# A change to a kernel

A Trainium2 kernel in Tile. Each change is traced through the code before it is run; then its result is given, and at the end why.

## The inputs

From the reference program:

~~~python
D_MODEL = 1024
BATCH = 1
SEQ = 512
DEPTH = 4
DEC_BATCH = 1
DEC_SEQ = 64
PAST_LEN = 256
CHUNK = 64
N_MIXERS = 3
N_A = (DEPTH + 2) // 3
N_B = (DEPTH + 1) // 3
N_C = DEPTH // 3
NORM_EPS = 1e-6
NEG_INF = -1e30
A_HEADS = 8
A_HEAD_DIM = D_MODEL // A_HEADS
A_WIDTH = A_HEADS * A_HEAD_DIM
A_BAND_CHUNKS = 9
A_REACH = (A_BAND_CHUNKS - 1) * CHUNK
A_REL_CLIP = 128
B_HEADS = 16
B_KV_HEADS = 4
B_HEAD_DIM = D_MODEL // B_HEADS
B_GROUP = B_HEADS // B_KV_HEADS
B_WIDTH = B_HEADS * B_HEAD_DIM
B_KV_WIDTH = B_KV_HEADS * B_HEAD_DIM
B_WINDOW = 128
B_BAND_CHUNKS = B_WINDOW // CHUNK + 1
B_REACH = B_WINDOW
C_HEADS = 16
C_NOPE = 64
C_ROPE = 32
C_QK = C_NOPE + C_ROPE
C_V = 64
C_Q_LORA = 512
C_KV_LORA = 256
C_WIDTH = C_HEADS * C_V
C_QBLOCK = 128
ROPE_THETA = 10000.0
kernel_name = 'hybrid_stream_encoder_step'
~~~

The reference program's inputs, by name, type and shape:

~~~text
x_prompt: float32 [1, 512, 1024]
x_sample: float32 [1, 64, 1024]
cache_a_k: float32 [2, 1, 256, 8, 128]
cache_a_v: float32 [2, 1, 256, 8, 128]
cache_b_k: float32 [1, 1, 128, 4, 64]
cache_b_v: float32 [1, 1, 128, 4, 64]
cache_c_kv: float32 [1, 1, 256, 256]
cache_c_kr: float32 [1, 1, 256, 32]
a_norm: float32 [2, 1024]
a_w_in: float32 [2, 1024, 4096]
a_q_norm: float32 [2, 128]
a_k_norm: float32 [2, 128]
a_rel_bias: float32 [2, 8, 257]
a_w_out: float32 [2, 1024, 1024]
b_norm: float32 [1, 1024]
b_w_in: float32 [1, 1024, 2560]
b_q_norm: float32 [1, 64]
b_k_norm: float32 [1, 64]
b_sinks: float32 [1, 16]
b_w_out: float32 [1, 1024, 1024]
c_norm: float32 [1, 1024]
c_w_in: float32 [1, 1024, 1824]
c_q_a_norm: float32 [1, 512]
c_w_qb: float32 [1, 512, 1536]
c_kv_a_norm: float32 [1, 256]
c_w_kvb: float32 [1, 256, 2048]
c_q_norm: float32 [1, 96]
c_k_norm: float32 [1, 96]
c_w_out: float32 [1, 1024, 1024]
~~~

## The kernel

This version passes the check below. Parts that the changes do not touch are left out, as marked.

~~~python
from contextlib import ExitStack
import numpy as np
import concourse.bass as bass
import concourse.tile as tile
from concourse import mybir
from concourse._compat import with_exitstack
F32 = mybir.dt.float32
F32R = mybir.dt.float32r
BF16 = mybir.dt.bfloat16
I32 = mybir.dt.int32
AF = mybir.ActivationFunctionType
ALU = mybir.AluOpType
AX = mybir.AxisListType.X
PSUM = bass.MemoryType.PSUM
D = 1024
KD = 8
SEQ = 512
DEC = 64
TOK = SEQ + DEC
PAST = 256
EPS = 1e-6
NEG = -1e30
TT = [(0, 128), (128, 128), (256, 128), (384, 128), (512, 64)]
HALF = TOK // 2
WT = 2 * TOK + DEC
MAGIC = float(0x5F3759DF)
@with_exitstack
def encoder_step(ctx: ExitStack, tc: tile.TileContext, I, O):
    nc = tc.nc
    V, S, G, PE = nc.vector, nc.scalar, nc.gpsimd, nc.tensor
    ld = nc.sync.dma_start
    const = ctx.enter_context(tc.tile_pool(name="const", bufs=1))
    big = ctx.enter_context(tc.tile_pool(name="big", bufs=2))
    wp = ctx.enter_context(tc.tile_pool(name="wp", bufs=9))
    work = ctx.enter_context(tc.tile_pool(name="work", bufs=2))
    tiny = ctx.enter_context(tc.tile_pool(name="tiny", bufs=6))
    ps = ctx.enter_context(tc.tile_pool(name="ps", bufs=2, space=PSUM))
    def sb(n, tag, bufs=None, dt=F32, pool=work):
        return pool.tile([128, n], dt, tag=tag, name=tag, bufs=bufs)
    def ps_mm():
        return ps.tile([128, 512], F32, tag="mm", name="mm", bufs=3)
    def ps_s():
        return ps.tile([128, 512], F32, tag="s", name="s", bufs=2)
    def ps_t():
        return ps.tile([128, 512], F32, tag="t", name="t", bufs=2)
    def ps_o():
        return ps.tile([128, 512], F32, tag="o", name="o", bufs=1)
    def v3(ap, n):
        return ap.rearrange("p (a b) -> p a b", b=n)
    def v4(ap, m, n):
        return ap.rearrange("p (a b c) -> p a b c", b=m, c=n)
    def bc(ap, *shape):
        return ap.to_broadcast(list(shape))
    ident = sb(128, "ident", pool=const)
# ... lines 55 to 60 left out
    def load_x(pool, src):
        x.clear()
        for t, (t0, tn) in enumerate(TT):
            xt = sb(D, f"x{t}", pool=pool)
            ld(xt[:tn], src[t0 : t0 + tn, :])
            x.append(xt)
    def col(src, n, tag, parts=128):
        c = sb(n, tag, pool=const)
        ld(c[:parts], src)
        return c
    def rstd(ss, tn, n, inv, eng=None):
        E = eng or V
        v = sb(n, "nv", pool=tiny)[:tn]
        y = sb(n, "ny", pool=tiny)[:tn]
        a = sb(n, "na", pool=tiny)[:tn]
        if isinstance(inv, list):
            for lo, hi, f in inv:
                E.tensor_scalar(out=v[:, lo:hi], in0=ss[:, lo:hi], scalar1=f, scalar2=EPS, op0=ALU.mult, op1=ALU.add)
        else:
            E.tensor_scalar(out=v, in0=ss, scalar1=inv, scalar2=EPS, op0=ALU.mult, op1=ALU.add)
        E.tensor_scalar(out=y.bitcast(I32), in0=v.bitcast(I32), scalar1=-0.5, scalar2=MAGIC, op0=ALU.mult, op1=ALU.add)
        for _ in range(3):
            E.tensor_tensor(out=a, in0=y, in1=y, op=ALU.mult)
            E.scalar_tensor_tensor(out=a, in0=a, scalar=-0.5, in1=v, op0=ALU.mult, op1=ALU.mult)
            E.scalar_tensor_tensor(out=y, in0=a, scalar=1.5, in1=y, op0=ALU.add, op1=ALU.mult)
        return y
    def split(h, l, src, eng=None):
        S.activation(h, src, AF.Copy)
        (eng or G).tensor_tensor(out=l, in0=src, in1=h.bitcast(F32), op=ALU.subtract)
    def load_w(srcs, n):
        w = sb(512, "ws", 3, pool=wp)
        c = 0
        for s in srcs:
            m = s.shape[-1]
            ld(w[:, c : c + m], s)
            c += m
        h = sb(512, "wh", dt=F32R, pool=wp)
        l = sb(512, "wl", dt=F32R, pool=wp)
        split(h[:, :n], l[:, :n], w[:, :n])
        return h, l
    def load_chunk(w, cols, kn=KD):
        n = sum(c[1] for c in cols)
        return [load_w([w[128 * k : 128 * k + 128, c0 : c0 + cn] for c0, cn in cols], n) for k in range(kn)]
    def lo_at(t0, nh):
        return nh if t0 == nh - DEC else nh + DEC + t0
    def mm_tok(xT, nh, t0, tn, pieces, n):
        p = ps_mm()
        last = len(pieces) - 1
        if tn == 128:
            out = p[:, :n]
            for i, (h, l) in enumerate(pieces):
                xh = xT[:, i, t0 : t0 + tn]
                xl = xT[:, i, nh + DEC + t0 : nh + DEC + t0 + tn]
                PE.matmul(out, xh, h[:, :n], start=(i == 0), stop=False)
                PE.matmul(out, xh, l[:, :n], start=False, stop=False)
                PE.matmul(out, xl, h[:, :n], start=False, stop=(i == last))
            return out
        out = p[:, :n]
        for i, (h, l) in enumerate(pieces):
            xs = xT[:, i, nh - DEC : nh + DEC]
            PE.matmul(out, xs, h[:, :n], start=(i == 0), stop=False)
            PE.matmul(out, xs, l[:, :n], start=False, stop=(i == last))
        lo = sb(512, "lo", 1)[:64, :n]
        S.activation(lo, out[64:128], AF.Copy)
        V.tensor_tensor(out=lo, in0=out[0:64], in1=lo, op=ALU.add)
        return lo
    def tr(out, in_, rows, perm=None):
        PE.transpose(out, in_, (perm or ident)[:rows, :rows])
    def hl_evac(dst_h, dst_l, src, gcol, n, tn):
        tmp = v3(sb(512, "hl", 2)[:, : n * 128], 128)[:, :, :tn]
        V.tensor_tensor(out=tmp, in0=src, in1=bc(gcol.unsqueeze(2), 128, n, tn), op=ALU.mult)
        split(dst_h, dst_l, tmp)
    def norm(t, gcol, xT):
        t0, tn = TT[t]
        ss = sb(1, "nss", pool=tiny)[:tn]
        junk = sb(D, "sq", 2, dt=BF16)[:tn]
        S.activation(junk, x[t][:tn], AF.Square, accum_out=ss)
        r = rstd(ss, tn, 1, 1.0 / D)
        for hf in range(2):
            xs = sb(512, "qs", 2)[:tn]
            V.tensor_scalar(out=xs, in0=x[t][:tn, hf * 512 : hf * 512 + 512], scalar1=r, scalar2=None, op0=ALU.mult)
            pt = v3(ps_t(), 128)
            for j in range(4):
                tr(pt[:, j, :tn], xs[:, j * 128 : j * 128 + 128], tn)
            k0 = hf * 4
            l0 = lo_at(t0, TOK)
            hl_evac(xT[:, k0 : k0 + 4, t0 : t0 + tn], xT[:, k0 : k0 + 4, l0 : l0 + tn], pt[:, :, :tn],
                    gcol[:, k0 : k0 + 4], 4, tn)
            if tn == DEC:
                V.tensor_copy(xT[:, k0 : k0 + 4, 2 * TOK : WT], xT[:, k0 : k0 + 4, TOK : TOK + DEC].bitcast(F32))
    def big_xT():
        return v3(big.tile([128, KD * WT], F32R, tag="T", name="T"), WT)
    def gates(xT, w, c0, ogs, done=None):
        pieces = load_chunk(w, [(c0, 128 * len(ogs))])
        for m, og in enumerate(ogs):
            for hf in range(2):
                cs = slice(hf * HALF, hf * HALF + HALF)
                ls = slice(TOK + DEC + cs.start, TOK + DEC + cs.stop)
                p = ps_mm()[:, :HALF]
                for k, (h, l) in enumerate(pieces):
                    wh = h[:, m * 128 : m * 128 + 128]
                    wl = l[:, m * 128 : m * 128 + 128]
                    PE.matmul(p, wh, xT[:, k, cs], start=(k == 0), stop=False)
                    PE.matmul(p, wh, xT[:, k, ls], start=False, stop=False)
                    PE.matmul(p, wl, xT[:, k, cs], start=False, stop=(k == KD - 1))
                th = sb(512, "sq", 2)[:, :HALF]
                S.activation(th, p, AF.Tanh, scale=0.5)
                g = th if done else og[:, cs]
                V.scalar_tensor_tensor(out=g, in0=th, scalar=1.0, in1=p, op0=ALU.add, op1=ALU.mult)
                if done:
                    G.tensor_tensor(out=og[:, cs], in0=og[:, cs], in1=g, op=ALU.mult)
            if done:
                done(m)
    def split_o(oT, b, src):
        S.activation(oT[:, b, :TOK], src, AF.Copy)
        for a, c in ((0, SEQ), (SEQ, TOK)):
            l0 = lo_at(a, TOK)
            G.tensor_tensor(out=oT[:, b, l0 : l0 + c - a], in0=src[:, a:c], in1=oT[:, b, a:c].bitcast(F32), op=ALU.subtract)
    def out_proj(w, oT, after):
        for nh in range(2):
            pieces = load_chunk(w, [(nh * 512, 512)])
            for t, (t0, tn) in enumerate(TT):
                p = mm_tok(oT, TOK, t0, tn, pieces, 512)
                xs = x[t][:tn, nh * 512 : nh * 512 + 512]
                V.tensor_tensor(out=xs, in0=p, in1=xs, op=ALU.add)
                after(t, nh)
    def o_evac(dst, o_ps, has_gate=False):
        if has_gate:
            V.scalar_tensor_tensor(out=dst, in0=o_ps, scalar=0.5, in1=dst, op0=ALU.mult, op1=ALU.mult)
        else:
            S.activation(dst, o_ps, AF.Copy, scale=0.5)
    def layer_a(li, xT):
        w = I["a_w_in"][li]
        with tc.tile_pool(name=f"la{li}", bufs=1, reuse_waits="tile") as lp:
# ... lines 195 to 199 left out
            def v_chunk(c):
                vt = v3(sb(5 * 512, "v", 1, pool=lp), 512)
                pieces = load_chunk(w, [(2048 + c * 512, 512)])
                for t, (t0, tn) in enumerate(TT):
                    p = mm_tok(xT, TOK, t0, tn, pieces, 512)
                    S.activation(vt[:tn, t, :], p, AF.Copy)
                    ld(O["av"][li, t0 : t0 + tn, c * 512 : c * 512 + 512], vt[:tn, t, :])
                return vt
            def qk_chunk(pr):
                pieces = load_chunk(w, [(pr * 256, 256), (1024 + pr * 256, 256)])
                qk = v3(sb(4 * TOK, "qk", 2, pool=lp), TOK)
                for t, (t0, tn) in enumerate(TT):
                    p = mm_tok(xT, TOK, t0, tn, pieces, 512)
                    sq = sb(512, "sq", 2)[:tn]
                    S.activation(sq, p, AF.Square)
                    ss = sb(4, "nss", pool=tiny)[:tn]
                    V.tensor_reduce(out=ss, in_=v3(sq, 128), axis=AX, op=ALU.add)
                    r = rstd(ss, tn, 4, 1.0 / 128)
                    qs = sb(512, "qs", 2)[:tn]
# ... lines 219 to 227 left out
            def softmax_tail(e, tot, rows):
                ri = sb(1, "ri", pool=tiny)[:rows]
                V.reciprocal(ri, tot)
                V.tensor_scalar(out=e, in0=e, scalar1=ri, scalar2=None, op0=ALU.mult)
            def attn_pair(pr, qk, vt):
# ... lines 233 to 235 left out
                R = I["a_rel"]
# ... lines 237 to 247 left out
                        sn = sb(512, "ex", 3)[:, :nk]
# ... lines 249 to 277 left out
                sn = sb(512, "ex", 3)[:, :320]
# ... lines 279 to 298 left out
                return tmps
            def gpair(pr, ogs):
                gates(xT, w, 3072 + 256 * pr, ogs, lambda m: split_o(oT, 2 * pr + m, ogs[m]))
            vt = v_chunk(0)
# ... lines 303 to 316 left out
    def layer_b(xT):
        w = I["b_w_in"][0]
        with tc.tile_pool(name="lb", bufs=1, reuse_waits="tile") as lp:
# ... lines 320 to 336 left out
            kT = v3(sb(4 * TOK, "kT", pool=lp), TOK)
# ... lines 338 to 346 left out
                sq = sb(512, "sq", 2)[:tn, :256]
                S.activation(sq, p[:, :256], AF.Square)
                S.activation(vt[:tn, t, :], p[:, 256:], AF.Copy)
                ss = sb(4, "nss", pool=tiny)[:tn]
                V.tensor_reduce(out=ss, in_=v3(sq, 64), axis=AX, op=ALU.add)
                r = rstd(ss, tn, 4, 1.0 / 64)
                qs = sb(512, "qs", 2)[:tn]
# ... lines 354 to 367 left out
                    sq = sb(512, "sq", 2)[:tn]
                    S.activation(sq, p, AF.Square)
                    ss = sb(8, "nss", pool=tiny)[:tn]
                    V.tensor_reduce(out=ss, in_=v3(sq, 64), axis=AX, op=ALU.add)
                    r = rstd(ss, tn, 8, 1.0 / 64)
                    qs = sb(512, "qs", 2)[:tn]
# ... lines 374 to 379 left out
            def sink_tail(nm, sums, sinks, n):
                d = sb(n, "sd", pool=tiny)
                V.tensor_tensor(out=d, in0=nm, in1=sinks, op=ALU.add)
                e4 = sb(n, "se", pool=tiny)
                S.activation(e4, d, AF.Exp)
                V.tensor_tensor(out=d, in0=e4, in1=sums, op=ALU.add)
                ri = sb(n, "ri", pool=tiny)
                V.reciprocal(ri, d)
                return ri
            def attn_group(g, qT):
                pb = 2 * (g % 2)
                bias = v3(sb(1024, "bb", 2, pool=lp), 256)
# ... lines 392 to 394 left out
                for t in range(4):
# ... lines 396 to 399 left out
                    exs = [v3(sb(512, "ex", 3), 256) for _ in range(2)]
# ... lines 401 to 421 left out
                    for c in range(nk // 128):
                        pt = v4(ps_t(), 2, 128)
                        for j in range(2):
                            for e in range(2):
                                tr(pt[:, e, j, :], exs[e][:, j, 128 * c : 128 * c + 128], 128)
                        pts = v4(sb(512, "pts", 2), 2, 128)
                        if c == 0:
                            S.activation(pts, pt, AF.Copy)
                        else:
                            V.tensor_copy(pts, pt)
                        ptl.append(pts)
                    for c, pts in enumerate(ptl):
                        for e in range(2):
                            PE.matmul(po[64 * e : 64 * e + 64, t % 2, :, :], vt[:, c0 + c, 64 * g : 64 * g + 64], pts[:, e, :, :],
                                      start=(c == 0), stop=(c == len(ptl) - 1))
                    if t % 2 == 1:
                        for j in range(2):
                            cs = slice(128 * (t - 1), 128 * (t + 1))
                            o_evac(v3(tmps[j][:, cs], 128), po[:, :, j, :])
                bs = v3(sb(384, "bs", 1, pool=lp), 192)
                ld(bs, I["bbias_s"][2 * g : 2 * g + 2].rearrange("j p c -> p j c"))
                s = v3(ps_s()[:, :384], 192)
                nm = sb(2, "nm", pool=tiny)
                sums = sb(2, "tot", pool=tiny)
                sn = v3(sb(512, "ex", 3)[:, :384], 192)
                ex = sn
                for j in range(2):
                    for e in range(2):
                        r = slice(64 * e, 64 * e + 64)
                        q = qT[r, pb + j, SEQ:TOK]
                        PE.matmul(s[r, j, 0:128], q, kc[r, g, :], start=True, stop=True)
                        PE.matmul(s[r, j, 128:192], q, kT[r, g, SEQ:TOK], start=True, stop=True)
                for j in range(2):
                    V.tensor_tensor_reduce(out=sn[:, j, :], in0=s[:, j, :], in1=bs[:, j, :], scale=-1.0,
                                           scalar=nsks[:, 2 * g + j : 2 * g + j + 1], op0=ALU.add, op1=ALU.min,
                                           accum_out=nm[:, j : j + 1])
                    S.activation(ex[:, j, :], sn[:, j, :], AF.Exp, bias=nm[:, j : j + 1], scale=-1.0, accum_out=sums[:, j : j + 1])
                ri = sink_tail(nm, sums, sks[:, 2 * g : 2 * g + 2], 2)
                for j in range(2):
                    V.tensor_scalar(out=ex[:, j, :], in0=ex[:, j, :], scalar1=ri[:, j : j + 1], scalar2=None, op0=ALU.mult)
                pt = v4(ps_t(), 2, 128)
                for j in range(2):
                    tr(pt[:, 0, j, :], ex[:, j, 0:128], 128)
                    tr(pt[:64, 1, j, :], ex[:, j, 128:192], 128)
                pts = v4(sb(512, "pts", 2), 2, 128)
                S.activation(pts[:, 0], pt[:, 0], AF.Copy)
                S.activation(pts[:64, 1], pt[:64, 1], AF.Copy)
                po = v3(ps_o()[:, :128], 64)
                for e in range(2):
                    r = slice(64 * e, 64 * e + 64)
                    PE.matmul(po[r], vc[:, 64 * g : 64 * g + 64], pts[:, 0, :, r], start=True, stop=False)
                for e in range(2):
                    r = slice(64 * e, 64 * e + 64)
                    PE.matmul(po[r], vt[:64, 4, 64 * g : 64 * g + 64], pts[:64, 1, :, r], start=False, stop=True)
                for j in range(2):
                    o_evac(tmps[j][:, SEQ:], po[:, j, :])
                return tmps
            def gpair(g, ogs):
                gates(xT, w, 1536 + 256 * g, ogs, lambda m: split_o(oT, 2 * g + m, ogs[m]))
            qT = q_chunk(0)
            og0 = attn_group(0, qT)
            qT1 = q_chunk(1)
            og1 = attn_group(1, qT)
            gpair(0, og0)
            og2 = attn_group(2, qT1)
            gpair(1, og1)
            og3 = attn_group(3, qT1)
            gpair(2, og2)
            gpair(3, og3)
        return oT
    def layer_c(xT):
        w = I["c_w_in"][0]
        with tc.tile_pool(name="lc", bufs=1, reuse_waits="tile") as lp:
            scale = 96 ** -0.5
            qag = col(I["c_q_a_norm"][0].rearrange("(k p) -> p k", p=128), 4, "qag")
            kvg = sb(256, "kvg", pool=lp)
            ld(kvg, I["c_kv_a_norm"].to_broadcast([128, 256]))
            qgc = sb(1, "cqg", pool=const)
            kgc = sb(1, "ckg", pool=const)
            for g, nm in ((qgc, "c_q_norm"), (kgc, "c_k_norm")):
                V.memset(g[:96], 1.0)
                ld(g[:64], I[nm][0, :64].rearrange("(p o) -> p o", o=1))
            V.tensor_scalar(out=qgc[:96], in0=qgc[:96], scalar1=scale, scalar2=None, op0=ALU.mult)
            cs = v3(sb(5 * 32, "cs", pool=lp), 32)
            sn_ = v3(sb(5 * 32, "sn_", pool=lp), 32)
            for tab, nm in ((cs, "rope_cos"), (sn_, "rope_sin")):
                ld(tab[:, 0:4], I[nm][:SEQ].rearrange("(t p) c -> p t c", p=128))
                ld(tab[:64, 4], I[nm][SEQ:])
            tabs = {}
            for nm in ("c_q_norm", "c_k_norm"):
                gb = sb(32, f"gb{nm}", pool=lp)
                ld(gb, I[nm][:, 64:96].to_broadcast([128, 32]))
                ta = v3(sb(5 * 32, f"ta{nm}", pool=lp), 32)
                tb = v3(sb(5 * 32, f"tb{nm}", pool=lp), 32)
                for (sl, rows) in ((slice(0, 4), 128), (slice(4, 5), 64)):
                    n = sl.stop - sl.start
                    V.tensor_tensor(out=ta[:rows, sl], in0=cs[:rows, sl], in1=bc(gb[:rows].unsqueeze(1), rows, n, 32), op=ALU.mult)
                    for a, b in ((0, 16), (16, 0)):
                        V.tensor_tensor(out=tb[:rows, sl, a : a + 16], in0=sn_[:rows, sl, a : a + 16],
                                        in1=bc(gb[:rows, b : b + 16].unsqueeze(1), rows, n, 16), op=ALU.mult)
                tabs[nm] = (ta, tb)
            def rope(out, y, tab, t, tn, n, E=G):
                ta, tb = tab
                t1 = v3(sb(128, "r1", 2)[:tn, : 32 * n], 32)
                t2 = v3(sb(128, "r2", 2)[:tn, : 32 * n], 32)
                E.tensor_tensor(out=t1, in0=y, in1=bc(ta[:tn, t].unsqueeze(1), tn, n, 32), op=ALU.mult)
                for a, b in ((0, 16), (16, 0)):
                    E.tensor_tensor(out=t2[:, :, a : a + 16], in0=y[:, :, b : b + 16],
                                    in1=bc(tb[:tn, t, a : a + 16].unsqueeze(1), tn, n, 16), op=ALU.mult)
                E.tensor_tensor(out=out, in0=t1, in1=t2, op=ALU.add)
            lat = big.tile([128, KD * WT], F32R, tag="T", name="T")
            cq = v3(lat[:, : 4 * 2 * TOK], 2 * TOK)
            NK = 832
            ckv = v3(lat[:, 8 * TOK : 8 * TOK + 4 * NK], 2 * NK)
            kr = v3(sb(7 * 32, "kr", pool=lp), 32)
            pieces = load_chunk(w, [(0, 512)])
            for t, (t0, tn) in enumerate(TT):
                p = mm_tok(xT, TOK, t0, tn, pieces, 512)
                ss = sb(1, "nss", pool=tiny)[:tn]
                junk = sb(512, "sq", 2)[:tn]
                S.activation(junk, p, AF.Square, accum_out=ss)
                r = rstd(ss, tn, 1, 1.0 / 512)
                c = sb(512, "qs", 2)[:tn]
                V.tensor_scalar(out=c, in0=p, scalar1=r, scalar2=None, op0=ALU.mult)
                pt = v3(ps_t(), 128)
                for j in range(4):
                    tr(pt[:, j, :tn], c[:, j * 128 : j * 128 + 128], tn)
                l0 = lo_at(t0, TOK)
                hl_evac(cq[:, :, t0 : t0 + tn], cq[:, :, l0 : l0 + tn], pt[:, :, :tn], qag, 4, tn)
            pieces = load_chunk(w, [(512, 288)])
            for t, (t0, tn) in enumerate(TT):
                p = mm_tok(xT, TOK, t0, tn, pieces, 288)
                ss = sb(2, "nss", pool=tiny)[:tn]
                junk = sb(512, "sq", 2)[:tn]
                S.activation(junk[:, :256], p[:, :256], AF.Square, accum_out=ss[:, 0:1])
                S.activation(junk[:, 256:288], p[:, 256:], AF.Square, accum_out=ss[:, 1:2])
                r = rstd(ss, tn, 2, [(0, 1, 1.0 / 256), (1, 2, 1.0 / 32)])
                c = sb(512, "qs", 2)[:tn, :256]
                V.scalar_tensor_tensor(out=c, in0=p[:, :256], scalar=r[:, 0:1], in1=kvg[:tn], op0=ALU.mult, op1=ALU.mult)
                y = sb(32, "y", 2)[:tn]
                V.tensor_scalar(out=y, in0=p[:, 256:], scalar1=r[:, 1:2], scalar2=None, op0=ALU.mult)
                kt = t if t < 4 else 6
                rope(kr[:tn, kt : kt + 1], y.unsqueeze(1), tabs["c_k_norm"], t, tn, 1)
                ld(O["ckv"][t0 : t0 + tn], c)
                ld(O["ckr"][t0 : t0 + tn], kr[:tn, kt])
                pt = v3(ps_t(), 128)
                for j in range(2):
                    tr(pt[:, j, :tn], c[:, j * 128 : j * 128 + 128], tn)
                k0 = 128 * kt
                l0 = lo_at(k0, NK)
                S.activation(ckv[:, :, k0 : k0 + tn], pt[:, 0:2, :tn], AF.Copy)
                V.tensor_tensor(out=ckv[:, :, l0 : l0 + tn], in0=pt[:, 0:2, :tn],
                                in1=ckv[:, :, k0 : k0 + tn].bitcast(F32), op=ALU.subtract)
            cst = v3(sb(512, "hl", 2), 256)
            ld(cst, I["cache_ckvT"].rearrange("(k p) t -> p k t", p=128))
            l0 = lo_at(SEQ, NK)
            split(ckv[:, :, 512:768], ckv[:, :, l0 : l0 + PAST], cst)
            ld(kr[:, 4:6], I["cache_c_kr"][0, 0].rearrange("(t p) c -> p t c", p=128))
            KT = [(128 * i, 128) for i in range(6)] + [(768, 64)]
            def q_group(g):
                pieces = load_chunk(I["c_w_qb"][0], [(384 * g, 384)], 4)
                qT = [v3(sb(2 * TOK, "q", 2, pool=lp), TOK) for _ in range(2)]
                for t, (t0, tn) in enumerate(TT):
                    p = mm_tok(cq, TOK, t0, tn, pieces, 384)
                    p3 = v3(p, 96)
                    sq = sb(512, "sq", 2)[:tn, :384]
                    S.activation(sq, p, AF.Square)
                    ss = sb(8, "nss", pool=tiny)[:tn]
                    V.tensor_reduce(out=ss[:, 0:4], in_=v3(sq, 96)[:, :, :64], axis=AX, op=ALU.add)
                    V.tensor_reduce(out=ss[:, 4:8], in_=v3(sq, 96)[:, :, 64:], axis=AX, op=ALU.add)
                    r = rstd(ss, tn, 8, [(0, 4, 1.0 / 64), (4, 8, 1.0 / 32)])
                    qs = v3(sb(512, "qs", 2)[:tn, :384], 96)
                    V.tensor_tensor(out=qs[:, :, :64], in0=p3[:, :, :64], in1=bc(r[:, 0:4].unsqueeze(2), tn, 4, 64), op=ALU.mult)
                    y = v3(sb(128, "y4", 2)[:tn], 32)
                    V.tensor_tensor(out=y, in0=p3[:, :, 64:], in1=bc(r[:, 4:8].unsqueeze(2), tn, 4, 32), op=ALU.mult)
                    rope(qs[:, :, 64:], y, tabs["c_q_norm"], t, tn, 4)
                    pt = v3(ps_t(), 128)
                    for j in range(4):
                        tr(pt[:96, j, :tn], qs[:, j, :], tn)
                    for j in range(2):
                        S.activation(qT[j][:96, :, t0 : t0 + tn], pt[:96, 2 * j : 2 * j + 2, :tn], AF.Copy, scale=qgc[:96])
                return qT
            def kv_group(g):
                pieces = load_chunk(I["c_w_kvb"][0], [(512 * g, 512)], 2)
                kT = [v3(sb(2 * NK, "k", 2, pool=lp), NK) for _ in range(2)]
                vt = [sb(7 * 128, "v", 2, pool=lp).rearrange("p (t c) -> p t c", c=128) for _ in range(2)]
                for t, (t0, tn) in enumerate(KT):
                    p = mm_tok(ckv, NK, t0, tn, pieces, 512)
                    p3 = v3(p, 128)
                    sq = sb(512, "sq", 2)[:tn, :256]
                    S.activation(v3(sq, 64), p3[:, :, :64], AF.Square)
                    ss = sb(4, "nss", pool=tiny)[:tn]
                    V.tensor_reduce(out=ss, in_=v3(sq, 64), axis=AX, op=ALU.add)
                    r = rstd(ss, tn, 4, 1.0 / 64)
                    qs = v3(sb(512, "qs", 2)[:tn, :384], 96)
                    V.tensor_tensor(out=qs[:, :, :64], in0=p3[:, :, :64], in1=bc(r.unsqueeze(2), tn, 4, 64), op=ALU.mult)
                    G.tensor_copy(qs[:, :, 64:], bc(kr[:tn, t].unsqueeze(1), tn, 4, 32))
                    for j in range(2):
                        S.activation(v3(vt[j][:tn, t, :], 64), p3[:, 2 * j : 2 * j + 2, 64:], AF.Copy)
                    pt = v3(ps_t(), 128)
                    for j in range(4):
                        tr(pt[:96, j, :tn], qs[:, j, :], tn)
                    for j in range(2):
                        V.tensor_scalar(out=kT[j][:96, :, t0 : t0 + tn], in0=pt[:96, 2 * j : 2 * j + 2, :tn], scalar1=kgc[:96],
                                        scalar2=None, op0=ALU.mult)
                return kT, vt
            cmask = sb(512, "cmask", pool=lp)
            G.memset(cmask, 0.0)
            G.memset(cmask[0:64, 448:512], NEG)
            def soft(s, n, mask):
                nm = sb(1, "nm", pool=tiny)
                ex = sb(512, "ex", 3)[:, :n]
                tot = sb(1, "tot", pool=tiny)
                if mask:
                    V.tensor_tensor_reduce(out=ex, in0=s, in1=cmask[:, 512 - n :], scale=-1.0, scalar=1e38,
                                           op0=ALU.add, op1=ALU.min, accum_out=nm)
                    S.activation(ex, ex, AF.Exp, bias=nm, scale=-1.0, accum_out=tot)
                else:
                    V.tensor_reduce(out=nm, in_=s, axis=AX, op=ALU.max, negate=True)
                    S.activation(ex, s, AF.Exp, bias=nm, accum_out=tot)
                ri = sb(1, "ri", pool=tiny)
                V.reciprocal(ri, tot)
                V.tensor_scalar(out=ex, in0=ex, scalar1=ri, scalar2=None, op0=ALU.mult)
                return ex
            def attn_pair(blk, qT, kT, vt):
                tmp, has = og[blk], blk < 4
                po = ps_o()
                for t in range(4):
                    nk = 128 * (t + 1)
                    ptl = []
                    for e in range(2):
                        s = ps_s()[:, :nk]
                        PE.matmul(s, qT[:96, e, 128 * t : 128 * t + 128], kT[:96, e, :nk], start=True, stop=True)
                        ex = soft(s, nk, True)
                        pt = ps_t()[:, :nk]
                        for c in range(t + 1):
                            tr(pt[:, 128 * c : 128 * c + 128], ex[:, 128 * c : 128 * c + 128], 128)
                        pts = sb(512, "pts", 2)[:, :nk]
                        S.activation(pts, pt, AF.Copy)
                        ptl.append(pts)
                    for c in range(t + 1):
                        for e in range(2):
                            PE.matmul(po[64 * e : 64 * e + 64, 128 * t : 128 * t + 128], vt[:, c, 64 * e : 64 * e + 64],
                                      ptl[e][:, 128 * c : 128 * c + 128], start=(c == 0), stop=(c == t))
                o_evac(tmp[:, :SEQ], po, has)
                s = ps_s()[:, :320]
                for e in range(2):
                    PE.matmul(s[64 * e : 64 * e + 64], qT[:96, e, SEQ:TOK], kT[:96, e, 512:832], start=True, stop=True)
                ex = soft(s, 320, False)
                pt = v3(ps_t(), 128)
                for c, cn in ((0, 128), (1, 128), (2, 64)):
                    tr(pt[:cn, c, :], ex[:, 128 * c : 128 * c + cn], 128)
                pts = v3(sb(512, "pts", 2), 128)
                S.activation(pts[:, 0:2, :], pt[:, 0:2, :], AF.Copy)
                S.activation(pts[:64, 2, :], pt[:64, 2, :], AF.Copy)
                po = ps_o()[:, :64]
                for c, cn in ((0, 128), (1, 128), (2, 64)):
                    for e in range(2):
                        r = slice(64 * e, 64 * e + 64)
                        PE.matmul(po[r], vt[:cn, 4 + c, r], pts[:cn, c, r], start=(c == 0), stop=(c == 2))
                o_evac(tmp[:, SEQ:], po, has)
            og = [sb(TOK, "og", 8, pool=lp) for _ in range(8)]
            def attend(g, qkv):
                qT, kT, vt = qkv
                for j in range(2):
                    attn_pair(2 * g + j, qT[j], kT[j], vt[j])
            def project(g):
                qT = q_group(g)
                return (qT,) + kv_group(g)
            def gpair(b0, done=None):
                gates(xT, w, 800 + 128 * b0, og[b0 : b0 + 2], done)
            qkv = project(0)
            gpair(0)
            attend(0, qkv)
            qkv = project(1)
            gpair(2)
            attend(1, qkv)
            qkv = project(2)
            attend(2, qkv)
            qkv = project(3)
            gpair(4, lambda m: None)
            attend(3, qkv)
            oT = big_xT()
            for b in range(6):
                split_o(oT, b, og[b])
            gpair(6, lambda m: split_o(oT, 6 + m, og[6 + m]))
        return oT
    gains = {}
    for nm, n in (("a", 2), ("b", 1), ("c", 1)):
        for i in range(n):
            gains[nm, i] = col(I[f"{nm}_norm"][i].rearrange("(k p) -> p k", p=128), KD, f"ng{nm}{i}")
    layers = [("a", 0), ("b", 0), ("c", 0), ("a", 1)]
    xT = big_xT()
    with tc.tile_pool(name="xp0", bufs=1) as xp:
# ... lines 716 to 718 left out
    dp = ctx.enter_context(tc.tile_pool(name="dp", bufs=1, space=bass.MemoryType.DRAM))
    x_src = I["x"]
    for i, (kind, li) in enumerate(layers):
        if kind == "a":
            oT = layer_a(li, xT)
        elif kind == "b":
            for la in range(2):
                ld(O["ak_c"][la], I["cache_a_k"][la, 0].rearrange("t h d -> t (h d)"))
                ld(O["av_c"][la], I["cache_a_v"][la, 0].rearrange("t h d -> t (h d)"))
            for nm in ("k", "v"):
                ld(O[f"b{nm}_c"], I[f"cache_b_{nm}"][0, 0, 64:].rearrange("t h d -> t (h d)"))
            oT = layer_b(xT)
        else:
            oT = layer_c(xT)
        x_new = dp.tile([TOK, D], F32, tag=f"xd{i}", name=f"xd{i}") if i < 3 else O["y"]
        nxt = {}
        def after(t, nh):
            t0, tn = TT[t]
            if i == 3:
                ld(x_new[t0 : t0 + tn, nh * 512 : nh * 512 + 512], x[t][:tn, nh * 512 : nh * 512 + 512])
            elif nh == 1:
                if t == 0:
                    nxt["xT"] = big_xT()
                ld(x_new[t0 : t0 + tn], x[t][:tn])
                norm(t, gains[layers[i + 1]], nxt["xT"])
        with tc.tile_pool(name=f"xp{i + 1}", bufs=1, reuse_waits="tile") as xp:
# ... lines 745 to 747 left out
        xT = nxt.get("xT")
_OUTS = {
# ... lines 750 to 757 left out
    "bv_c": (64, 256),
    "ckv": (TOK, 256),
    "ckr": (TOK, 32),
}
def _constants():
# ... lines 763 to 771 left out
    inv = (np.float32(10000.0) ** (-np.arange(half, dtype=np.float32) / np.float32(half))).astype(np.float32)
    pos = np.concatenate([np.arange(SEQ), PAST + np.arange(DEC)]).astype(np.float32)
    ang = pos[:, None] * inv[None, :]
    cos, sin = np.cos(ang).astype(np.float32), np.sin(ang).astype(np.float32)
# ... lines 776 to 780 left out
        "bbias_s": np.ascontiguousarray(samp),
        "rope_cos": np.concatenate([cos, cos], 1),
        "rope_sin": np.concatenate([-sin, sin], 1),
    }
def kernel(**inputs):
    import concourse.bacc as _bacc
    from concourse.bass_utils import run_bass_kernel_spmd as _run
    a = {k: np.asarray(v) for k, v in inputs.items()}
    arrays = _constants()
    arrays["x"] = np.concatenate([a["x_prompt"][0], a["x_sample"][0]], 0)
    for nm in ("a_w_in", "a_q_norm", "a_k_norm", "a_w_out", "b_w_in", "b_q_norm", "b_k_norm", "b_sinks", "b_w_out",
               "c_w_in", "c_q_a_norm", "c_w_qb", "c_kv_a_norm", "c_w_kvb", "c_q_norm", "c_k_norm", "c_w_out",
               "a_norm", "b_norm", "c_norm", "cache_a_k", "cache_a_v", "cache_b_k", "cache_b_v", "cache_c_kr"):
        arrays[nm] = a[nm]
    arrays["a_rel"] = a["a_rel_bias"][:, :, np.clip(639 - np.arange(640), 0, 256)]
    arrays["cache_akT"] = a["cache_a_k"][:, 0].transpose(0, 2, 3, 1)
    arrays["cache_bkT"] = a["cache_b_k"][0, 0].transpose(1, 2, 0)
    arrays["cache_ckvT"] = a["cache_c_kv"][0, 0].T
    arrays = {f"in_{k}": np.ascontiguousarray(v) for k, v in arrays.items()}
    nc = _bacc.Bacc("TRN2", target_bir_lowering=False, num_devices=1)
    ins = {k[3:]: nc.dram_tensor(k, v.shape, mybir.dt.from_np(v.dtype), kind="ExternalInput").ap() for k, v in arrays.items()}
    outs = {k: nc.dram_tensor(f"out_{k}", s, F32, kind="ExternalOutput").ap() for k, s in _OUTS.items()}
    with tile.TileContext(nc, schedule_with_timeline_sim=True) as tc:
        encoder_step(tc, ins, outs)
    res = _run(nc, [arrays], core_ids=[0]).results[0]
    r = {k: np.asarray(res[f"out_{k}"]) for k in _OUTS}
    akT = r["akT"].transpose(0, 3, 1, 2)
    av = r["av"].reshape(2, TOK, 8, 128)
    ak_c = r["ak_c"].reshape(2, PAST, 8, 128)
    av_c = r["av_c"].reshape(2, PAST, 8, 128)
    bk = r["bkT"].transpose(2, 0, 1)
    bv = r["bv"].reshape(192, 4, 64)
    out = (
# ... lines 814 to 818 left out
        bv[None, None, :128],
        r["ckv"][None, None, :SEQ],
        r["ckr"][None, None, :SEQ],
        np.concatenate([ak_c, akT[:, SEQ:]], 1)[:, None],
        np.concatenate([av_c, av[:, SEQ:]], 1)[:, None],
        np.concatenate([r["bk_c"].reshape(64, 4, 64), bk[128:]], 0)[None, None],
        np.concatenate([r["bv_c"].reshape(64, 4, 64), bv[128:]], 0)[None, None],
        r["ckv"][None, None, SEQ:],
        r["ckr"][None, None, SEQ:],
    )
    return tuple(np.ascontiguousarray(o) for o in out)
~~~

## The check

Each version is built for the chip and then run in the instruction-level simulator with its race detector on. The run must end, and the outputs must be finite and agree with the reference within bounds. A version can fail by a data race, a semaphore race, a deadlock, NaN or inf, wrong values, a read of memory that it has not written, or a refusal by the build. The simulator fills memory that was never written with NaN and refuses most reads of bytes that still belong to an earlier tile. Tile gives a tile its slot at its first write; tiles of one tag take their slots in the order in which the code first writes them, while other ready work may be reordered; a deadlock over slots is found when the kernel is built.

## Change 1, to the kernel above

~~~diff
--- before.py
+++ after.py
@@ -103,24 +103,25 @@
         return [load_w([w[128 * k : 128 * k + 128, c0 : c0 + cn] for c0, cn in cols], n) for k in range(kn)]
     def lo_at(t0, nh):
         return nh if t0 == nh - DEC else nh + DEC + t0
-    def mm_tok(xT, nh, t0, tn, pieces, n):
-        p = ps_mm()
+    def mm_tok(xT, nh, t0, tn, pieces, n, p=None, c0=0, w0=0):
+        p = p or ps_mm()
         last = len(pieces) - 1
-        if tn == 128:
-            out = p[:, :n]
-            for i, (h, l) in enumerate(pieces):
+        out = p[:, c0 : c0 + n]
+        ws = slice(w0, w0 + n)
+        for i, (h, l) in enumerate(pieces):
+            if tn == 128:
                 xh = xT[:, i, t0 : t0 + tn]
                 xl = xT[:, i, nh + DEC + t0 : nh + DEC + t0 + tn]
-                PE.matmul(out, xh, h[:, :n], start=(i == 0), stop=False)
-                PE.matmul(out, xh, l[:, :n], start=False, stop=False)
-                PE.matmul(out, xl, h[:, :n], start=False, stop=(i == last))
+                PE.matmul(out, xh, h[:, ws], start=(i == 0), stop=False)
+                PE.matmul(out, xh, l[:, ws], start=False, stop=False)
+                PE.matmul(out, xl, h[:, ws], start=False, stop=(i == last))
+            else:
+                xs = xT[:, i, nh - DEC : nh + DEC]
+                PE.matmul(out, xs, h[:, ws], start=(i == 0), stop=False)
+                PE.matmul(out, xs, l[:, ws], start=False, stop=(i == last))
+        if tn == 128:
             return out
-        out = p[:, :n]
-        for i, (h, l) in enumerate(pieces):
-            xs = xT[:, i, nh - DEC : nh + DEC]
-            PE.matmul(out, xs, h[:, :n], start=(i == 0), stop=False)
-            PE.matmul(out, xs, l[:, :n], start=False, stop=(i == last))
-        lo = sb(512, "lo", 1)[:64, :n]
+        lo = sb(512, "hl", 2)[:64, :n]
         S.activation(lo, out[64:128], AF.Copy)
         V.tensor_tensor(out=lo, in0=out[0:64], in1=lo, op=ALU.add)
         return lo
@@ -501,7 +502,7 @@
             for g, nm in ((qgc, "c_q_norm"), (kgc, "c_k_norm")):
                 V.memset(g[:96], 1.0)
                 ld(g[:64], I[nm][0, :64].rearrange("(p o) -> p o", o=1))
-            V.tensor_scalar(out=qgc[:96], in0=qgc[:96], scalar1=scale, scalar2=None, op0=ALU.mult)
+            V.scalar_tensor_tensor(out=qgc[:96], in0=qgc[:96], scalar=scale, in1=kgc[:96], op0=ALU.mult, op1=ALU.mult)
             cs = v3(sb(5 * 32, "cs", pool=lp), 32)
             sn_ = v3(sb(5 * 32, "sn_", pool=lp), 32)
             for tab, nm in ((cs, "rope_cos"), (sn_, "rope_sin")):
@@ -533,7 +534,8 @@
             cq = v3(lat[:, : 4 * 2 * TOK], 2 * TOK)
             NK = 832
             ckv = v3(lat[:, 8 * TOK : 8 * TOK + 4 * NK], 2 * NK)
-            kr = v3(sb(7 * 32, "kr", pool=lp), 32)
+            kslot = [v3(sb(2 * NK, f"k{j}", pool=lp), NK) for j in range(2)]
+            vslot = [v3(sb(7 * 128, f"v{j}", pool=lp), 128) for j in range(2)]
             pieces = load_chunk(w, [(0, 512)])
             for t, (t0, tn) in enumerate(TT):
                 p = mm_tok(xT, TOK, t0, tn, pieces, 512)
@@ -561,13 +563,16 @@
                 y = sb(32, "y", 2)[:tn]
                 V.tensor_scalar(out=y, in0=p[:, 256:], scalar1=r[:, 1:2], scalar2=None, op0=ALU.mult)
                 kt = t if t < 4 else 6
-                rope(kr[:tn, kt : kt + 1], y.unsqueeze(1), tabs["c_k_norm"], t, tn, 1)
+                kr = sb(32, "kr", 2)[:tn]
+                rope(kr.unsqueeze(1), y.unsqueeze(1), tabs["c_k_norm"], t, tn, 1)
                 ld(O["ckv"][t0 : t0 + tn], c)
-                ld(O["ckr"][t0 : t0 + tn], kr[:tn, kt])
+                ld(O["ckr"][t0 : t0 + tn], kr)
                 pt = v3(ps_t(), 128)
                 for j in range(2):
                     tr(pt[:, j, :tn], c[:, j * 128 : j * 128 + 128], tn)
+                tr(pt[:32, 2, :tn], kr, tn)
                 k0 = 128 * kt
+                V.tensor_copy(kslot[0][64:96, 0, k0 : k0 + tn], pt[:32, 2, :tn])
                 l0 = lo_at(k0, NK)
                 S.activation(ckv[:, :, k0 : k0 + tn], pt[:, 0:2, :tn], AF.Copy)
                 V.tensor_tensor(out=ckv[:, :, l0 : l0 + tn], in0=pt[:, 0:2, :tn],
@@ -576,11 +581,12 @@
             ld(cst, I["cache_ckvT"].rearrange("(k p) t -> p k t", p=128))
             l0 = lo_at(SEQ, NK)
             split(ckv[:, :, 512:768], ckv[:, :, l0 : l0 + PAST], cst)
-            ld(kr[:, 4:6], I["cache_c_kr"][0, 0].rearrange("(t p) c -> p t c", p=128))
-            KT = [(128 * i, 128) for i in range(6)] + [(768, 64)]
+            ld(kslot[0][64:96, 0, 512:768], I["cache_ckrT"])
+            for j, e in ((0, 1), (1, 0), (1, 1)):
+                V.tensor_copy(kslot[j][64:96, e, :], kslot[0][64:96, 0, :])
             def q_group(g):
                 pieces = load_chunk(I["c_w_qb"][0], [(384 * g, 384)], 4)
-                qT = [v3(sb(2 * TOK, "q", 2, pool=lp), TOK) for _ in range(2)]
+                qT = [v3(sb(2 * TOK, "q", 3, pool=lp), TOK) for _ in range(2)]
                 for t, (t0, tn) in enumerate(TT):
                     p = mm_tok(cq, TOK, t0, tn, pieces, 384)
                     p3 = v3(p, 96)
@@ -601,29 +607,29 @@
                     for j in range(2):
                         S.activation(qT[j][:96, :, t0 : t0 + tn], pt[:96, 2 * j : 2 * j + 2, :tn], AF.Copy, scale=qgc[:96])
                 return qT
-            def kv_group(g):
-                pieces = load_chunk(I["c_w_kvb"][0], [(512 * g, 512)], 2)
-                kT = [v3(sb(2 * NK, "k", 2, pool=lp), NK) for _ in range(2)]
-                vt = [sb(7 * 128, "v", 2, pool=lp).rearrange("p (t c) -> p t c", c=128) for _ in range(2)]
-                for t, (t0, tn) in enumerate(KT):
-                    p = mm_tok(ckv, NK, t0, tn, pieces, 512)
-                    p3 = v3(p, 128)
-                    sq = sb(512, "sq", 2)[:tn, :256]
-                    S.activation(v3(sq, 64), p3[:, :, :64], AF.Square)
-                    ss = sb(4, "nss", pool=tiny)[:tn]
+            def kv_pair(pr, pieces):
+                kT, vt = kslot[pr % 2], vslot[pr % 2]
+                for ts, tn in (((0, 1), 128), ((2, 3), 128), ((4, 5), 128), ((6,), 64)):
+                    n = len(ts)
+                    p = ps_mm()
+                    for i, t in enumerate(ts):
+                        r_ = mm_tok(ckv, NK, 128 * t, tn, pieces, 256, p, 256 * i, 256 * (pr % 2))
+                    p = (p if n == 2 else r_)[:, : 256 * n]
+                    p4 = v4(p, 2, 128)
+                    sq = sb(512, "sq", 2)[:tn, : 128 * n]
+                    S.activation(v4(sq, 2, 64), p4[:, :, :, :64], AF.Square)
+                    S.activation(v4(vt[:tn, ts[0] : ts[0] + n, :].rearrange("p t c -> p (t c)"), 2, 64), p4[:, :, :, 64:], AF.Copy)
+                    ss = sb(4, "nss", pool=tiny)[:tn, : 2 * n]
                     V.tensor_reduce(out=ss, in_=v3(sq, 64), axis=AX, op=ALU.add)
-                    r = rstd(ss, tn, 4, 1.0 / 64)
-                    qs = v3(sb(512, "qs", 2)[:tn, :384], 96)
-                    V.tensor_tensor(out=qs[:, :, :64], in0=p3[:, :, :64], in1=bc(r.unsqueeze(2), tn, 4, 64), op=ALU.mult)
-                    G.tensor_copy(qs[:, :, 64:], bc(kr[:tn, t].unsqueeze(1), tn, 4, 32))
-                    for j in range(2):
-                        S.activation(v3(vt[j][:tn, t, :], 64), p3[:, 2 * j : 2 * j + 2, 64:], AF.Copy)
-                    pt = v3(ps_t(), 128)
-                    for j in range(4):
-                        tr(pt[:96, j, :tn], qs[:, j, :], tn)
-                    for j in range(2):
-                        V.tensor_scalar(out=kT[j][:96, :, t0 : t0 + tn], in0=pt[:96, 2 * j : 2 * j + 2, :tn], scalar1=kgc[:96],
-                                        scalar2=None, op0=ALU.mult)
+                    r = rstd(ss, tn, 2 * n, 1.0 / 64)
+                    qs = sb(512, "qs", 2)[:tn, : 128 * n]
+                    V.tensor_tensor(out=v3(qs, 64), in0=v3(p, 128)[:, :, :64], in1=bc(r.unsqueeze(2), tn, 2 * n, 64), op=ALU.mult)
+                    pt = ps_t()[:, : n * tn]
+                    for i in range(n):
+                        tr(pt[:, 128 * i : 128 * i + tn], qs[:, 128 * i : 128 * i + 128], tn)
+                    k0 = 128 * ts[0]
+                    V.tensor_copy(kT[:64, 0, k0 : k0 + n * tn], pt[:64])
+                    S.activation(kT[:64, 1, k0 : k0 + n * tn], pt[64:], AF.Copy)
                 return kT, vt
             cmask = sb(512, "cmask", pool=lp)
             G.memset(cmask, 0.0)
@@ -681,26 +687,29 @@
                         PE.matmul(po[r], vt[:cn, 4 + c, r], pts[:cn, c, r], start=(c == 0), stop=(c == 2))
                 o_evac(tmp[:, SEQ:], po, has)
             og = [sb(TOK, "og", 8, pool=lp) for _ in range(8)]
-            def attend(g, qkv):
-                qT, kT, vt = qkv
-                for j in range(2):
-                    attn_pair(2 * g + j, qT[j], kT[j], vt[j])
-            def project(g):
-                qT = q_group(g)
-                return (qT,) + kv_group(g)
             def gpair(b0, done=None):
                 gates(xT, w, 800 + 128 * b0, og[b0 : b0 + 2], done)
-            qkv = project(0)
+            qT, kv = {}, {}
+            def q_proj(g):
+                qT[2 * g], qT[2 * g + 1] = q_group(g)
+            def kv_proj(p):
+                if p % 2 == 0:
+                    kv["w"] = load_chunk(I["c_w_kvb"][0], [(256 * p, 512)], 2)
+                kv[p] = kv_pair(p, kv["w"])
+            q_proj(0)
+            kv_proj(0)
+            kv_proj(1)
             gpair(0)
-            attend(0, qkv)
-            qkv = project(1)
-            gpair(2)
-            attend(1, qkv)
-            qkv = project(2)
-            attend(2, qkv)
-            qkv = project(3)
-            gpair(4, lambda m: None)
-            attend(3, qkv)
+            for p in range(8):
+                attn_pair(p, qT.pop(p), *kv.pop(p))
+                if p % 2 == 0 and p < 6:
+                    q_proj(p // 2 + 1)
+                if p < 6:
+                    kv_proj(p + 2)
+                if p == 0:
+                    gpair(2)
+                if p == 6:
+                    gpair(4, lambda m: None)
             oT = big_xT()
             for b in range(6):
                 split_o(oT, b, og[b])
@@ -790,11 +799,12 @@
     arrays["x"] = np.concatenate([a["x_prompt"][0], a["x_sample"][0]], 0)
     for nm in ("a_w_in", "a_q_norm", "a_k_norm", "a_w_out", "b_w_in", "b_q_norm", "b_k_norm", "b_sinks", "b_w_out",
                "c_w_in", "c_q_a_norm", "c_w_qb", "c_kv_a_norm", "c_w_kvb", "c_q_norm", "c_k_norm", "c_w_out",
-               "a_norm", "b_norm", "c_norm", "cache_a_k", "cache_a_v", "cache_b_k", "cache_b_v", "cache_c_kr"):
+               "a_norm", "b_norm", "c_norm", "cache_a_k", "cache_a_v", "cache_b_k", "cache_b_v"):
         arrays[nm] = a[nm]
     arrays["a_rel"] = a["a_rel_bias"][:, :, np.clip(639 - np.arange(640), 0, 256)]
     arrays["cache_akT"] = a["cache_a_k"][:, 0].transpose(0, 2, 3, 1)
     arrays["cache_bkT"] = a["cache_b_k"][0, 0].transpose(1, 2, 0)
+    arrays["cache_ckrT"] = a["cache_c_kr"][0, 0].T
     arrays["cache_ckvT"] = a["cache_c_kv"][0, 0].T
     arrays = {f"in_{k}": np.ascontiguousarray(v) for k, v in arrays.items()}
     nc = _bacc.Bacc("TRN2", target_bir_lowering=False, num_devices=1)
~~~

### Trace

1. Hunks in order.
 - `mm_tok` gains `p`, `c0`, `w0`; its `lo` tile moves from tag "lo" (1 slot) to "hl" (2 slots).
 - `qgc` is multiplied by `scale` and `kgc`.
 - `kr` in `lp` gives way to persistent `kslot` (k0, k1) and `vslot` (v0, v1).
 - The latent loop makes a 2-slot `kr`, transposes it to `pt[:32, 2]` and copies it to partitions 64:96.
 - The cached rope keys are loaded from the new `cache_ckrT`, and three copies replicate the rope rows.
 - Tag "q" goes from 2 to 3 slots.
 - `kv_group` becomes `kv_pair`, two token tiles per "mm" bank.
 - The schedule is rewritten, and `kv["w"]` is held for two `kv_proj` calls.
 - The host adds `cache_ckrT` and drops `cache_c_kr`.

2. `mm_tok`. With default arguments the slices equal the old ones. In `kv_pair`, `c0` is 0 then 256, and `w0` is 0 or 256 inside the 512-column weights. Does the second group's `start` spoil the first in the same bank? The Trainium skill's PSUM page says it clears bits and not data across the bank. The first group has issued its last matmul by then and matmuls complete in order, so nothing more accumulates there. For t=5, `xl` is columns 832+64+640=1536 to 1664, the exact end of `2 * NK`. For t=6, `xs` is 768:896, with the low part at 832:896, where `lo_at(768, 832)` put it.

3. The "hl" tag. `lo` is written by ACT, then rewritten by V in place, and its readers finish without needing a later "hl" tile. In the `cq` loop `hl_evac` follows the read of `p` into `c`. Two slots suffice.

4. Gains. Both columns are memset and loaded in the `for g, nm` loop before `V.scalar_tensor_tensor(out=qgc[:96], ... in1=kgc[:96]`. Rows 0:64 hold q gain × k gain × scale, and rows 64:96 hold scale, since the rope gains sit in `tabs`. The dot product is unchanged although k loses its `kgc` factor. All operands start at partition 0.

5. Rope rows. `tr(pt[:32, 2, :tn], kr, tn)` reads [tn, 32] and writes [32, tn]. The V copy reads PSUM partitions 0:32 and writes 64:96, one input. Column cover: t=0..3 give 0:512, the DMA gives 512:768, and t=4 with `kt`=6 gives 768:832. Together that is all 832 columns before `V.tensor_copy(kslot[j][64:96, e, :], kslot[0][64:96, 0, :])`. `cache_ckrT` is (32, 256) and matches its destination. Unwritten reads: none.

6. `kv_pair` shapes. For n=2, `p4` is [128, 2, 2, 128], `sq` 256 columns, `ss` 4, `qs` 256, and `pt` [128, 256] with both transposes filled. For n=1, `r_` is [64, 256] and `pt` is [128, 64]. `pt[:64]` is head 0 and `pt[64:]` is head 1; the latter is shifted to partitions 0:64 by ACT. Tokens 0..831 are all written, and `vt` rows 0:64 of t=6 are what attention reads.

7. Slots of "q". Group 0 takes two of three. After `attn_pair(0)` group 1 uses the third and the freed one, while tile 1 is still live for `attn_pair(1)`. Before group 2, pairs 1 and 2 are done, leaving two free. That closes.

8. Space. Net growth is 4608 (q) + 256 (kr) − 2048 (lo) − 896 (old kr) = 1920 bytes. Layer c: big 77824, wp 43008, work about 26112, `lp` 59904, which is 206848. Tiny adds about 1728 and the visible constants about 1 KiB, near 209.6 thousand against about 212,800. The left-out setup lines keep this from being exact, but the visible sum fits.

9. Weight slots. `wp` has `bufs=9`, and "wh" and "wl" take that default. Who is live when?
 - `q_proj(0)` takes 4, `kv_proj(0)` loads 2, and `kv_proj(1)` uses those 2 at once. Then `gpair(0)` loads 8, after the kv pair's last use, so 8 fit.
 - Trip p=0: `attn_pair(0)`, `q_proj(1)` (4 pieces, then free), and `kv_proj(2)` loads 2 pieces, columns 512:1024. Then `gpair(2)` asks for KD = 8 pieces.
 - Trip p=1: `kv_proj(3)` does not load, since 3 is odd. It reads `kv["w"]`, the pieces loaded by `kv_proj(2)`.
 So those 2 tiles stay live across `gpair(2)`: 2 + 8 = 10 against 9 slots, on both "wh" and "wl".

10. Can reordering rescue it? The eighth piece of `gpair(2)` needs a slot. Seven are its own earlier pieces, which `gates` reads until the last block (m=1, hf=1). The other two wait for `kv_proj(3)`. Could `kv_proj(3)` run early? Its `ps_mm()` tiles come after the four "mm" tiles of `gpair(2)`, and "mm" has 3 slots. The first three can be opened with piece 0, but none can finish, since k=7 needs the eighth piece. The fourth block's tile therefore gets no bank, and `kv_proj(3)`'s tile, ordered after it, gets none either. The cycle closes: piece 7 → release of `kv["w"]` → `kv_proj(3)` "mm" → fourth gate "mm" → first gate block → piece 7.

11. Is the old schedule free of this? `project(1)` loaded and consumed its kv pieces wholly before `gpair(2)`, so at most 8 were needed at once. The new holding pattern is what differs.

12. Remaining trips. p=2 and p=4 load kv pieces, and no gate lies between them and `kv_proj(5)` and `kv_proj(7)`. `gpair(4)` at p=6 follows the last kv use. Only p=0 oversubscribes.

13. Weighing. Values, shapes and coverage close, and space appears to fit. The weight-slot cycle depends on printed counts and on the fixed first-write order, not on timing. The forecast is a deadlock over slots found at build, with the `gpair(2)` weight load stuck behind the kv weights kept for `kv_proj(3)`.

Verdict before the run: it deadlocks (chance of passing: 4 in 100).

### Result

The version deadlocked.

~~~text
DeadlockException: Deadlock detected!
Tile T_11987 (needed by I-11988, InstActivation from kernel.py::176) is waiting for a slot of tag 'T' (without tag= or offset=, a tile's tag is its name) of pool 'big' (bufs=2); all of that tag's slots are held by T_6741, T_7084.
Tile wh_9179 (needed by I-9181, InstActivation from kernel.py::88) is waiting for a slot of tag 'wh' (without tag= or offset=, a tile's tag is its name) of pool 'wp' (bufs=9); all of that tag's slots are held by wh_8975, wh_8981, wh_9137, wh_9143, wh_9149, wh_9155, wh_9161, wh_9167, wh_9173.
Tile ws_9801 (needed by I-9802, InstDMACopy from kernel.py::95) is waiting for a slot of tag 'ws' (without tag= or offset=, a tile's tag is its name) of pool 'wp' (bufs=3); all of that tag's slots are held by ws_9177, ws_9789, ws_9795.
Tile mm_9267 (needed by I-9268, InstMatmult from kernel.py::164) is waiting for a slot of tag 'mm' (without tag= or offset=, a tile's tag is its name) of pool 'ps' (bufs=3); all of that tag's slots are held by mm_9183, mm_9211, mm_9239.
Tile ex_9666 (needed by I-9668, InstCustomDveAnt from kernel.py::642) is waiting for a slot of tag 'ex' (without tag= or offset=, a tile's tag is its name) of pool 'work' (bufs=3); all of that tag's slots are held by ex_9621, ex_9635, ex_9651.
Tile s_9698 (needed by I-9699, InstMatmult from kernel.py::660) is waiting for a slot of tag 's' (without tag= or offset=, a tile's tag is its name) of pool 'ps' (bufs=2); all of that tag's slots are held by s_9663, s_9682.
If the tiles on a line above must be live at the same time, raise bufs= for their tag or give some of them another tag.
  line 813, in kernel: with tile.TileContext(nc, schedule_with_timeline_sim=True) as tc:
~~~

## Trying a fix

Steps 9 and 10 found it. `wh_9179` is the eighth `gpair(2)` piece; `wh_8975` and `wh_8981` are the pieces kept for `kv_proj(3)`, and `wh_9137` to `wh_9173` are the other seven. `mm_9267` is the fourth gate block, behind `mm_9183`, `mm_9211` and `mm_9239`.

~~~diff
--- before.py
+++ after.py
@@ -707,5 +707,5 @@
                 if p < 6:
                     kv_proj(p + 2)
-                if p == 0:
+                if p == 1:
                     gpair(2)
                 if p == 6:
~~~

On trip 1 `gpair(2)` follows `kv_proj(3)`, the last reader of the two held pieces, so its eight fit in nine slots. It still writes `og[2]` and `og[3]` before `attn_pair(2)` and `attn_pair(3)` multiply by them. No later gate falls between a kv load and its second use, and `gpair(4)` comes after `kv_proj(7)`. Slot sizes stay as they were, near 209.6 thousand bytes of about 212,800. The remaining risk is a fault that the deadlock hid, in the new rope rows. Chance of passing: 88 in 100.

The patched version passed the check.

The pass confirms that placing `gpair(2)` after `kv_proj(3)` breaks the slot cycle. It also clears, for the check, the space and rope-row risks of the forecast; the patched version was not run on a chip. The patch cures the fault and keeps the whole change. It gives up only the place of the `gpair(2)` matmuls before `attn_pair(1)`. No other printed place needs mending.

## Why change 1 failed

A slot comes free only after its tile's last use, and tiles of one tag are first written in code order. Both are rules of Tile; the counts come from the code. Before the change, `project(1)` loaded its kv pieces and used them up inside `kv_group`, before `gpair(2)` asked for its eight, so no earlier weights stayed live across a gate call.

On a chip. The build stops while the instructions are being ordered, so no program exists and nothing reaches a chip.

The trace in hindsight. Step 9 decided it with "2 + 8 = 10 against 9 slots", and step 10 closed the way out through the three "mm" banks. Steps 11 and 12 hold as well: no gate lies between `kv_proj(4)` and `kv_proj(5)` or between `kv_proj(6)` and `kv_proj(7)`. The recounts agree: 1664 is the end of `2 * NK`, growth is 1920 bytes, and the four pools of step 8 sum to 206848. Step 8's total rested partly on left-out setup lines; the patched version keeps the same tiles, so its pass settles space, gains and rope rows for the check.

To carry over. When a change keeps loaded weights across a later call, add the held tiles to that call's own demand on the tag, and check whether the held tiles' last reader needs another tag's slot, such as a PSUM bank, that is queued behind that call.
